# A change to a kernel

A Trainium2 kernel in Tile. Each change is traced through the code before it is run; then its result is given, and at the end why.

## The inputs

From the reference program:

~~~python
D_MODEL = 2048
BATCH = 1
SEQ = 256
DEPTH = 1
MEM_LEN = 256
RMS_EPS = 1e-6
MLSTM_HEADS = 4
MLSTM_WIDTH = D_MODEL // 2
MLSTM_V_DIM = MLSTM_WIDTH // MLSTM_HEADS
MLSTM_QK_DIM = MLSTM_V_DIM // 2
MLSTM_QK_WIDTH = MLSTM_HEADS * MLSTM_QK_DIM
MLSTM_CHUNK = 64
GATE_SOFTCAP = 15.0
RWKV_WIDTH = D_MODEL // 2
RWKV_HEAD = 64
RWKV_HEADS = RWKV_WIDTH // RWKV_HEAD
RWKV_DECAY_RANK = 64
RWKV_A_RANK = 64
RWKV_GATE_RANK = 160
RWKV_GN_EPS = 64e-5
MLSTM_COLS = (MLSTM_QK_WIDTH, MLSTM_QK_WIDTH, MLSTM_WIDTH, MLSTM_WIDTH, MLSTM_HEADS, MLSTM_HEADS)
RWKV_COLS = (RWKV_WIDTH, RWKV_WIDTH, RWKV_WIDTH, RWKV_DECAY_RANK, RWKV_A_RANK, RWKV_GATE_RANK)
MLSTM_TOTAL = sum(MLSTM_COLS)
RWKV_TOTAL = sum(RWKV_COLS)
GATE_TOTAL = 2 * D_MODEL
IN_COLS = MLSTM_TOTAL + RWKV_TOTAL + GATE_TOTAL
XATTN_HEADS = 4
XATTN_HEAD_DIM = 128
XATTN_WIDTH = XATTN_HEADS * XATTN_HEAD_DIM
D_FF = 4 * D_MODEL
CONV_WIDTH = 3
kernel_name = "hybrid_mlstm_rwkv7_gated_xattn_convffn"
~~~

The reference program's inputs, by name, type and shape:

~~~text
x: float32 [1, 256, 2048]
mem: float32 [1, 256, 2048]
mix_pre_norm: float32 [1, 2048]
w_in: float32 [1, 2048, 10536]
mlstm_b_i: float32 [1, 4]
mlstm_b_f: float32 [1, 4]
mlstm_head_norm: float32 [1, 1024]
rwkv_mu: float32 [1, 3360]
rwkv_w0: float32 [1, 1024]
rwkv_w_up: float32 [1, 64, 1024]
rwkv_a0: float32 [1, 1024]
rwkv_a_up: float32 [1, 64, 1024]
rwkv_g_up: float32 [1, 160, 1024]
rwkv_k_k: float32 [1, 1024]
rwkv_k_a: float32 [1, 1024]
rwkv_r_k: float32 [1, 16, 64]
rwkv_ln_g: float32 [1, 1024]
rwkv_ln_b: float32 [1, 1024]
w_branch_a: float32 [1, 1024, 2048]
w_branch_b: float32 [1, 1024, 2048]
w_mix_out: float32 [1, 2048, 2048]
mix_post_norm: float32 [1, 2048]
xattn_pre_norm: float32 [1, 2048]
mem_norm: float32 [1, 2048]
xattn_wq: float32 [1, 2048, 512]
xattn_wkv: float32 [1, 2048, 1024]
xattn_wo: float32 [1, 512, 2048]
xattn_post_norm: float32 [1, 2048]
ffn_pre_norm: float32 [1, 2048]
ffn_w_up: float32 [1, 2048, 16384]
ffn_conv_w: float32 [1, 3, 16384]
ffn_conv_b: float32 [1, 16384]
ffn_w_down: float32 [1, 8192, 2048]
ffn_post_norm: float32 [1, 2048]
~~~

## The kernel

This version passes the check below. Parts that the changes do not touch are left out, as marked.

~~~python
import math
from contextlib import ExitStack
import numpy as np
import concourse.bass as bass
import concourse.tile as tile
from concourse import mybir
F32 = mybir.dt.float32
F32R = mybir.dt.float32r
AF = mybir.ActivationFunctionType
ALU = mybir.AluOpType
AX = mybir.AxisListType
P = 128
D = 2048
S = 256
# ... lines 15 to 20 left out
_COLS = [
    ("mixg", 16), ("xg", 16), ("mg", 16), ("fg", 16), ("hn", 8), ("mu", 27),
    ("a0", 8), ("w0", 8), ("kk", 8), ("ka", 8), ("rk", 8), ("lng", 8), ("lnb", 8),
# ... lines 24 to 52 left out
class Spread:
# ... lines 54 to 71 left out
    def add(self, gen, chain=0, phase=0, back=False, ahead_of=None, free=False):
        s = {"gen": gen, "done": False, "gap": chain, "next": self.tick + phase, "free": free}
        if ahead_of in self.back:
            self.back.insert(self.back.index(ahead_of), s)
        else:
            (self.chains if chain else self.back if back else self.bulk).append(s)
        return s
# ... lines 79 to 95 left out
    def patience(self, s, n):
        for _ in range(n):
# ... lines 98 to 113 left out
def _layer(ctx, tc, nc, d, dbg):
    act, dve = Meter(nc.scalar, 200.0, 0.83), Meter(nc.vector, 70.0, 1.04)
    pool, pe, sp = nc.gpsimd, nc.tensor, nc.sync
    side = Spread(act, dve)
    cp = ctx.enter_context(tc.tile_pool(name="cp", bufs=1))
    wp = ctx.enter_context(tc.tile_pool(name="wp", bufs=4))
    mp = ctx.enter_context(tc.tile_pool(name="mp", bufs=1))
    pp = ctx.enter_context(tc.tile_pool(name="pp", bufs=4, space=bass.MemoryType.PSUM))
# ... lines 122 to 129 left out
    def C(name, tag, shape=None, dt=F32):
        return mp.tile(shape or [P, S], dt, tag=tag, bufs=1, name=name)
    def small(name, shape, bufs=2):
        return mp.tile(shape, F32, tag="sm_" + name, bufs=bufs, name=name)
    def acc(name, shape=None):
        return pp.tile(shape or [P, 512], F32, tag="acc", bufs=4, name=name)
    def aux(name, shape=None):
        return pp.tile(shape or [P, 512], F32, tag="aux", bufs=4, name=name)
    def mm(out, lhsT, rhs, start=True, stop=True):
        pe.matmul(out, lhsT, rhs, start=start, stop=stop, skip_group_check=True)
    def keep_warm(n):
        q = aux("warm", [P, P])
        for _ in range(n):
# ... lines 143 to 148 left out
    up = C("up", "bg0", [P, 1024])
    def pcol(n, i=0, w=1):
        return par[:, PC[n] + i:PC[n] + i + w]
    def ccol(n, w, o=0):
        return con[:, CC[n] + o:CC[n] + o + w]
    ident = ccol("id", 128)
    E2 = [slice(0, 64), slice(64, 128)]
# ... lines 156 to 162 left out
    bf = C("bf", "ysb0", [P, P])
    pool.memset(bf, 0.0)
    for e in range(2):
        pool.memset(bf[E2[e], e * 64:e * 64 + 64], 1.0)
    pool.tensor_copy(bones, bf)
    seg = C("seg", "m1")
# ... lines 169 to 172 left out
    def rstd_of(out, ss, n, eps=EPS):
        v = small("var", [P, 8])[:, 0:out.shape[1]]
        dve.tensor_scalar(v, ss, 1.0 / n, eps, op0=ALU.mult, op1=ALU.add)
# ... lines 176 to 179 left out
    def split(hi, lo, src):
        act.copy(hi, src)
        dve.tensor_sub(lo, src, hi)
    def split_gain(hi, lo, src, g):
        act.activation(hi, src, AF.Identity, scale=g)
        dve.scalar_tensor_tensor(lo, src, g, hi, op0=ALU.mult, op1=ALU.subtract)
    def bc(ap, n):
        return ap.unsqueeze(1).broadcast_to((ap.shape[0], n, ap.shape[1]))
    class Stat:
# ... lines 189 to 193 left out
        def start(self):
            self.acc = C(self.name, self.tag, [P, 2, S])
        def square(self):
            return C("sq", f"{self.sq}{self.n % 2}", [P, 2, S])
        def add(self, src):
            if self.n == 0:
                self.start()
                act.activation(self.acc, src, AF.Square)
            else:
                q = self.square()
                act.activation(q, src, AF.Square)
                dve.tensor_add(self.acc, self.acc, q)
            self.n += 1
        def fold(self):
            dve.tensor_add(self.acc[:, 0], self.acc[:, 0], self.acc[:, 1])
        def ones_of(self, vs, start=False, stop=False):
            if start:
                self.q = aux("stb", [P, S])
            for i, v in enumerate(vs):
                mm(self.q, ones.broadcast_to((P, P)), v, start=start and i == 0, stop=stop and i + 1 == len(vs))
        def last(self):
            self.rb = cp.tile([P, S], F32, tag="strb", bufs=1, name=self.name + "_b")
            act.activation(self.rb, self.q, AF.Ln, scale=1.0 / D, bias=epsc)
            act.activation(self.rb, self.rb, AF.Exp, scale=-0.5)
            self.done = True
        def column(self):
            q = aux("st", [P, 2])
# ... lines 221 to 224 left out
        def row(self):
            q = aux("stb", [P, S])
            for t in range(2):
                mm(q[:, t * P:(t + 1) * P], self.rc[:, t:t + 1].broadcast_to((P, P)), ident)
            return q
        def column_of_sums(self, n=1):
            self.fold()
            for _ in range(n):
# ... lines 233 to 235 left out
            for _ in range(n):
                yield
            self.done = True
        def early_column(self):
            self.fold()
            for _ in range(5):
# ... lines 242 to 249 left out
    def block(kind, srcs, xs, evac, before=None, cols=512, pool_=None, pre=None, bankwise=False, tail=0):
# ... lines 251 to 255 left out
    class Feed:
# ... lines 257 to 275 left out
                    r = wp.tile(list(s.shape), F32, tag="raw", bufs=4, name="raw")
# ... lines 277 to 288 left out
        def hi(self, upto):
            while self.ns <= min(upto, len(self.src) - 1):
                self.dma(self.ns)
                r = self.raw[self.ns]
                wh = self.staged("wh", r, self.ns)
                nc.scalar.copy(wh, r)
                self.st[self.ns] = [wh, None]
                self.ns += 1
        def first(self):
            r, wh, wl = self.raw.pop(0), self.staged("wh", self.src[0], 0), self.staged("wl", self.src[0], 0)
            nc.vector.tensor_copy(wh[:, 0], r[:, 0])
            for kj in range(2):
                x_split(0, kj)
                if kj:
                    nc.scalar.copy(wh[:, 1], r[:, 1])
                nc.vector.tensor_sub(wl[:, kj], r[:, kj], wh[:, kj])
            self.st[0] = [wh, wl]
            self.ns = self.nl = 1
        def lo(self, upto):
            self.hi(upto)
            while self.nl <= min(upto, len(self.src) - 1):
                r = self.raw.pop(self.nl)
                wl = self.staged("wl", r, self.nl)
                nc.vector.tensor_sub(wl, r, self.st[self.nl][0])
                self.st[self.nl][1] = wl
                self.nl += 1
    def halves(banks, wx, first, last, g):
        wh, wl, xh, xl = wx
        c = slice(g * S, (g + 1) * S)
        for t in range(2):
            o, r = banks[g][:, t], slice(t * P, t * P + P)
            mm(o, xh[:, r], wh[:, c], start=(first and t == 0), stop=False)
            mm(o, xl[:, r], wh[:, c], start=False, stop=False)
            mm(o, xh[:, r], wl[:, c], start=False, stop=last)
    def tm_products(o, t, c, wx, first, last):
        wh, wl, xh, xl = wx
        t = slice(t // P * P, t // P * P + P)
        c = slice(c, c + o.shape[1])
        mm(o, xh[:, t], wh[:, c], start=first, stop=False)
        mm(o, xl[:, t], wh[:, c], start=False, stop=False)
        mm(o, xh[:, t], wl[:, c], start=False, stop=last)
# ... lines 330 to 342 left out
    def run():
        order = visits()
        feed = Feed([("xv" if b is xv else b["kind"], s) for b, c0, c1 in order for s in b["srcs"][c0:c1]])
# ... lines 346 to 351 left out
        for b, c0, c1 in order:
            if c0 == 0:
# ... lines 354 to 359 left out
                for _ in range(n):
# ... lines 361 to 366 left out
                if b["bankwise"]:
                    b["apart"] = aux("fm", [P, S])
            banks, nm, k = b["banks"], b["cols"] // P, b["k"]
            nk = sum(s.shape[1] for s in b["srcs"])
            srcs, tail = b["srcs"][c0:c1], []
# ... lines 372 to 375 left out
            for ci, s in enumerate(srcs):
                if b["pre"]:
                    b["pre"](ci, feed)
# ... lines 379 to 384 left out
                wh, wl = feed.st.pop(i)
                for kj in range(s.shape[1]):
                    xh, xl = b["xs"](k) if kj else ahead
                    first, last = k == 0, k == nk - 1
                    if b["kind"] == "fm":
                        steps = []
                        for m in range(nm):
                            o = banks[m // 2][:, m % 2]
                            a, c = wh[:, kj, m * P:(m + 1) * P], wl[:, kj, m * P:(m + 1) * P]
# ... lines 394 to 404 left out
                    elif b is xv:
                        for g in range(2):
                            halves(banks, (wh[:, kj], wl[:, kj], xh, xl), first, last, g)
                    else:
                        for g, o in enumerate(banks):
                            n = o.shape[1]
                            tm_products(o, g * P * n // b["cols"], g * n % b["cols"], (wh[:, kj], wl[:, kj], xh, xl),
# ... lines 412 to 419 left out
            if nt:
# ... lines 421 to 430 left out
                for g, o in enumerate(banks):
                    if b["kind"] == "tm":
                        for si, (wh, wl, xh, xl) in enumerate(steps):
                            if b is xv:
                                halves(banks, (wh, wl, xh, xl), False, si == n - 1, g)
                            else:
                                tm_products(o, g * P * 512 // b["cols"], g * 512 % b["cols"], (wh, wl, xh, xl), False,
# ... lines 438 to 440 left out
                    else:
# ... lines 442 to 444 left out
                        for ti, (si, m) in enumerate(turns):
                            if g and ti == 2 * n - 2:
                                b["mid"](banks)
                            wh, wl, xh, xl = steps[si]
                            c = slice((g * 2 + m) * P, (g * 2 + m + 1) * P)
                            q = b["apart"] if g and m else o[:, m]
                            mm(q, wh[:, c], xh, start=ti == 0 or (bool(g and m) and si == 0), stop=False)
                            mm(q, wh[:, c], xl, start=False, stop=False)
                            mm(q, wl[:, c], xh, start=False, stop=si == n - 1)
# ... lines 454 to 472 left out
    def x_split(c, j):
        split_gain(hh[:, c * 2 + j], hl[:, c * 2 + j], xq[c][:, j], pcol("mixg", c * 2 + j))
# ... lines 475 to 479 left out
    def pre_r0(ci, feed):
        if ci == 0:
# ... lines 482 to 486 left out
        if ci + 3 < 8:
            x_piece(ci + 3)
        else:
            for c in range((ci - 5) * 2, (ci - 5) * 2 + 2):
                st0.add(xq[c])
        if ci == 4:
            sp.dma_start(con, d["con"])
    def pre_sm(ci, feed):
        if ci == 0:
            sp.dma_start(up[0:64], d["w_up"])
        if ci == 1:
            sp.dma_start(up[64:128], d["a_up"])
    M, tasks = {}, {}
    flip = [0]
    def PR():
        flip[0] += 1
        if flip[0] % 2:
            M["pr"] = C("pr", "bg1", [P, 2, 2, S])
        return M["pr"][:, 1 - flip[0] % 2]
    def shiftmix(out, pr, mi, rows=slice(0, P)):
        act.activation(out[rows], pr[rows], AF.Copy, scale=om[rows, mi:mi + 1])
        dve.scalar_tensor_tensor(out[rows, 1:S], pr[rows, 0:S - 1], pcol("mu", mi)[rows], out[rows, 1:S],
                                 op0=ALU.mult, op1=ALU.add)
    def statistic():
        dve.tensor_scalar(om, pcol("mu", 0, 27), -1.0, 1.0, op0=ALU.mult, op1=ALU.add)
        dve.tensor_scalar(oka, pcol("ka", 0, 8), -1.0, 1.0, op0=ALU.mult, op1=ALU.add)
# ... lines 513 to 516 left out
    def sm_evac(ps):
        s1, s2 = T2("smw"), C("smr", "mt1", [P, 2, 96])
        pool.memset(s2, 0.0)
        for t in range(2):
            r = st0.rc[:, t:t + 1]
            act.activation(s1[:, t], ps[t][:, 0:256], AF.Copy, scale=r)
            act.activation(s2[:, t, 0:36], ps[t][:, 256:292], AF.Copy, scale=r)
            act.activation(s2[:, t, 64:68], ps[t][:, 292:296], AF.Copy, scale=r)
        for _ in range(3):
            yield
        pr, p2 = aux("smT", [P, 2, S]), aux("smT", [P, S])
        for j in range(2):
            for t in range(2):
                pe.transpose(pr[:, j, t * P:(t + 1) * P], s1[:, t, j * P:(j + 1) * P], ident)
        for t in range(2):
            pe.transpose(p2[0:96, t * P:(t + 1) * P], s2[:, t], ident)
        wa, gl = C("wa", "m0"), T2("gl")
        gl0, gl1 = gl[:, 0], gl[:, 1]
        shiftmix(wa, pr[:, 0], 24)
        shiftmix(gl0, pr[:, 1], 25)
        yield
        shiftmix(gl1, p2, 26, slice(0, 32))
        R = [T2("rows") for _ in range(4)]
        M["rows"] = R
        tasks["gates"] = side.add(gates(), chain=1)
        act.copy(R[0][0:4, 0], p2[32:36])
        act.copy(R[0][0:4, 1], p2[64:68])
        act.activation(wa[0:64], wa[0:64], AF.Tanh)
        tasks["smr"] = side.add(sm_rest(wa, gl0, gl1), back=True)
        yield
    def sm_rest(wa, gl0, gl1):
        hid = [C("xw", "mt1", dt=F32R), C("xa", "mt0", dt=F32R)]
        uh, ul = U("uh", [P, 2, 1024], F32R), C("ul", "au0", [P, 1024], F32R)
        for i, h in enumerate(hid):
            act.copy(h[E2[i]], wa[E2[i]])
            dve.tensor_sub(h[E2[1 - i]], wa[E2[i]], h[E2[i]])
# ... lines 553 to 579 stand in the diff
        yield
    cols = cp.tile([P, 8, 4], F32, name="cols")
    enm = cp.tile([P, 2, 4], F32, name="enm")
    IS, YQ, YF = 6, 2, 2
    CI = {(0, 0): 0, (0, 1): 1, (0, 2): 2, (0, 3): 3, (1, 2): 4, (1, 3): 5}
    id4 = cp.tile([4, 4], F32R, name="id4")
    def gates():
        act.copy(id4, con[0:4, 0:4])
        RT = M["rows"]
        R = [RT[i // 2][0:4, i % 2] for i in range(8)]
        R4 = [r.rearrange("p (c t) -> p c t", c=4) for r in R]
        dve.tensor_scalar(R[0], R[0], pcol("bi")[0:4], None, op0=ALU.add)
        dve.tensor_scalar(R[1], R[1], pcol("bf")[0:4], None, op0=ALU.add)
        act.activation(RT[0][0:4], RT[0][0:4], AF.Tanh, scale=1.0 / CAP)
        yield
        tables("natural_log_exp_and_others")
        act.activation(R[2], R[1], AF.Exp, scale=-CAP)
        dve.tensor_scalar(R[0], R[0], CAP, None, op0=ALU.mult)
        dve.tensor_scalar(R[3], R[2], 1.0, None, op0=ALU.add)
# ... lines 599 to 603 left out
        dve.scalar_tensor_tensor(R[4], R[4], -1.0, R[5], op0=ALU.mult, op1=ALU.add)
        yield
        dve.tensor_tensor_scan(R[5], seg[0:4], R[4], 0.0, op0=ALU.mult, op1=ALU.add)
        dve.tensor_scalar(R[2], seg[0:4], 1.0, 1e30, op0=ALU.subtract, op1=ALU.mult)
# ... lines 608 to 628 left out
            for c in range(4):
                if c < dq:
                    dve.tensor_scalar(csr[dq][:, c], cl4[:, c], wsum[:, c, dq:dq + 1], None, op0=ALU.add)
                elif c < 2 * (dq // 2) + 2:
                    pool.tensor_copy(csr[dq][:, c], cl4[:, c])
            yield
        for _ in range(4):
            yield
        fl = lambda v: v.rearrange("p c t -> p (c t)")
        q8 = aux("gcol", [P, 8, 4])
        for i, (v, h) in enumerate(((cl4, 0), (csr[1], 0), (csr[2], 0), (csr[3], 0), (csr[2], 1), (csr[3], 1),
                                    (m4, 0), (m4, 1))):
            pe.transpose(q8[:, i], fl(v)[:, h * P:(h + 1) * P], con[0:4, 0:4])
        dve.tensor_copy(cols, q8)
        act.activation(enm, cols[:, 6:8], AF.Exp, scale=-1.0)
        yield
        pw = U("pw", [P, 4, 384])
        M["pw"] = pw
        g2 = T2("g2", dt=F32R)
# ... lines 648 to 659 stand in the diff
                    o = jt * 256 + dq * 64 - jt * 128
                    dve.tensor_scalar(pw[:, h, o:o + 64], q[:, j, dq * 64:(dq + 1) * 64], cols[:, ci, h:h + 1], 0.0,
                                      op0=ALU.subtract, op1=ALU.max)
                yield
        for h in range(4):
            act.activation(pw[:, h], pw[:, h], AF.Exp, scale=-1.0)
        for o in (0, 256):
            for e in range(2):
                v = pw[E2[e], :, o + e * 64:o + e * 64 + 64]
                dve.tensor_mul(v, v, bc(ccol("im", 64)[E2[e]], 4))
            pool.memset(pw[E2[1], :, o:o + 64], 0.0)
        yield
    pce = cp.tile([P, 8, 4], F32, name="pce")
    def r_evac(hf):
        def gen(ps):
            if hf == 0:
                yield from statistic()
                M["rr"] = U("rr")
# ... lines 678 to 686 left out
    def k_evac(hf):
        def gen(ps):
            if hf == 0:
                M["KR"] = big("KR", [P, 8, 4, 2, 64])
                M["BK"] = big("BK", [P, 8, 4, 2, 64])
            kr = M["BK"].rearrange("p a c s t -> p a (c s t)")
# ... lines 693 to 705 left out
    def k_group(p0):
        yield from side.patience(tasks["smr"], 60)
        KR, BK, at, lw, rr = M["KR"], M["BK"], M["at"], M["lw"], M["rr"]
        ss = slice(p0, p0 + 2)
# ... lines 710 to 715 left out
        else:
            kt = [C("kt", f"au{i}", [P, 2, 2, S]) for i in range(2)]
            k2, kk, nr, ep = (kt[i // 2][:, i % 2] for i in range(4))
        kr = BK.rearrange("p a c s t -> p a (c s t)")[:, ss, 0:S]
        f8 = lambda v: v.rearrange("p a (c t) -> p (a c) t", c=4)
        KR8, BK8 = (v[:, ss].rearrange("p a c s t -> p (a c) s t") for v in (KR, BK))
        cum = lw[:, ss]
        for j in range(2):
            dve.tensor_tensor_scan(cum[:, j], seg, cum[:, j], 0.0, op0=ALU.mult, op1=ALU.add)
        for j in range(2):
            act.activation(kk[:, j], kr[:, j], AF.Identity, scale=pcol("kk", p0 + j))
# ... lines 727 to 734 left out
        for j in range(2):
            act.activation(k2[:, j], at[:, p0 + j], AF.Identity, scale=pcol("ka", p0 + j), bias=oka[:, p0 + j:p0 + j + 1])
        dve.tensor_mul(kk, kk, nr)
        dve.tensor_mul(KR8[:, :, 1], f8(rr[:, ss]), f8(ep))
        dve.scalar_tensor_tensor(KR8[:, :, 0, 1:64], f8(kk)[:, :, 1:64], -1.0, f8(ep)[:, :, 0:63],
                                 op0=ALU.mult, op1=ALU.mult)
        dve.tensor_scalar(KR8[:, :, 0, 0], f8(kk)[:, :, 0], -1.0, None, op0=ALU.mult)
# ... lines 742 to 747 left out
        for e in range(2):
            dve.tensor_mul(BK8[E2[e], :, e], f8(kk)[E2[e]], f8(nr)[E2[e]])
            dve.tensor_mul(BK8[E2[e], :, 1 - e], f8(k2)[E2[e]], f8(nr)[E2[e]])
        yield
        for j in range(2):
            dve.scalar_tensor_tensor(rr[:, p0 + j], rr[:, p0 + j], pcol("rk", p0 + j), k2[:, j], op0=ALU.mult, op1=ALU.mult)
        yield
    def head_sums(name, v):
        h, l = T2("hsh", dt=F32R), T2("hsl", dt=F32R)
        yield
        split(h, l, v)
        for _ in range(4):
            yield
        q = aux(name, [P, 2, S])
        for j in range(2):
            mm(q[:, j], bones, h[:, j], stop=False)
            mm(q[:, j], bones, l[:, j], start=False)
        return q
    def inverses():
        yield from side.patience(tasks["k"], 60)
        KR, BK = M["KR"], M["BK"]
        flat = lambda v: v.rearrange("p a b -> p (a b)")
        L = C("L", "au0", [P, 32, 32])
        pool.memset(L, 0.0)
        pool.memset(flat(L)[:, 0:1024:33], 1.0)
# ... lines 773 to 784 stand in the diff
            dve.scalar_tensor_tensor(o, v[:, :, 32:64], ccol("bd", 1, 32), o, op0=ALU.mult, op1=ALU.add)
            yield
        A = C("A", "au1", [P, 32, 32])
        dve.transpose(flat(A), flat(comp))
        yield
        tmp = C("tmp", "bg0", [P, 1024])
        for j in range(31):
            n = j + 1, 31 - j
            o = tmp[:, 0:n[0] * n[1]].rearrange("p (r i) -> p r i", r=n[0])
            dve.tensor_tensor(o, L[:, 0:j + 1, j].unsqueeze(2).broadcast_to((P,) + n),
                              A[:, j, j + 1:32].unsqueeze(1).broadcast_to((P,) + n), op=ALU.mult)
            dve.tensor_add(L[:, 0:j + 1, j + 1:32], L[:, 0:j + 1, j + 1:32], o)
            if j % 2:
                yield
        M["cmt"] = U("cmt", [P, 2, 32, 32])
        dve.transpose(flat(M["cmt"][:, 0]), flat(L))
        Lt = C("Lt", "au1", [P, 32, 32])
        act.copy(Lt, L.rearrange("p c i -> p i c"))
        yield
# ... lines 804 to 807 left out
    def start_rwkv():
        if M.get("inv") and ("v", 0) in M and ("v", 1) in M and "r" not in tasks:
            tasks["r"] = side.add(rwkv(), chain=GAP, phase=4)
    def v_evac(hf):
        def gen(ps):
# ... lines 813 to 822 left out
            for _ in range(4):
                yield
            qs = [aux("vt", [P, 4, 128]) for _ in range(2)]
            for t in range(2):
                for j in range(4):
                    pe.transpose(qs[t][:, j], M["vT"][:, hf * 4 + j, t * P:(t + 1) * P], ident)
            for t in range(2):
                act.copy(M["vt"][:, t, hf * 512:(hf + 1) * 512], qs[t])
# ... lines 831 to 835 left out
    def bonus(hf):
        yield from side.patience(tasks["k"], 60)
        M["bv"] = M["vT"]
        for g in range(2):
            p0 = hf * 4 + g * 2
            q = yield from head_sums("bon", M["rr"][:, p0:p0 + 2])
            dve.tensor_mul(M["bv"][:, p0:p0 + 2], q, M["vT"][:, p0:p0 + 2])
# ... lines 843 to 845 left out
    def rwkv():
        KR, BK, vt, cmt = M["KR"], M["BK"], M["vt"], M["cmt"]
# ... lines 848 to 850 left out
        H = range(2)
        heads = [(hf, j, e) for hf in H for j in range(4) for e in H]
        bg = [C("bg", f"bg{hf}", [P, 2, 512]) for hf in H]
        bkt = [bg[hf][:, 0].rearrange("p (j t) -> p j t", j=4) for hf in H]
        gx = [C("gx", f"gx{hf}", [P, 512]) for hf in H]
        gr = [[v.rearrange("p (e j t) -> p e j t", e=2, j=4) for v in (bg[hf][:, 1], gx[hf])] for hf in H]
        au = [C("au", f"au{hf}", [P, 2, 2, 4, 64]) for hf in H]
        ab, uv = [v[:, 0] for v in au], [v[:, 1] for v in au]
        m0, m1 = [C("m", f"m{i}", [P, 2, 4, 32]) for i in H]
        quart = [[slice(e * 64 + b * 32, e * 64 + b * 32 + 32) for e in H] for b in H]
        mt = [C("mt", f"mt{hf}", [P, 4, 64]) for hf in H]
        ysb = [None, None]
        def gram(c, hf):
            qs = [aux("gram", [P, 4, 128]) for _ in H]
            for j in range(4):
                for e in H:
                    mm(qs[e][:, j], flat(BK[E2[e], hf * 4 + j, c]), flat(KR[E2[e], hf * 4 + j, c]))
            def evac():
                for e in H:
                    dve.tensor_mul(ab[hf][:, e], qs[e][:, :, 0:64], bc(sm, 4))
                    dve.tensor_mul(gr[hf][c % 2][:, e], qs[e][:, :, 64:128], bc(im, 4))
            return evac
        def turn(q, c, hf, js):
            for j in js:
                pe.transpose(q[:, j - js[0]], flat(BK[:, hf * 4 + j, c]), ident)
# ... lines 876 to 884 left out
        def values(c):
            for hf in H:
                v = vt[E2[c % 2], c // 2, hf * 512:(hf + 1) * 512].rearrange("p (j e v) -> p e j v", j=4, e=2)
                for e in H:
                    act.copy(uv[hf][E2[1 - e], e], v[:, e])
        def carried(c):
            for hf in H:
                for e in H:
                    act.copy(ab[hf][E2[e], e], KR[E2[e], hf * 4:hf * 4 + 4, c, 0])
                    act.copy(uv[hf][E2[e], e], T[hf][E2[e]])
        def quarter(name, c, js, more):
            q = aux(name, [P, 512])
# ... lines 897 to 899 left out
        def level1(q, v, more):
            for hf, j, e in heads:
                mm(v[quart[1][e], hf, j], ab[hf][quart[0][e], e, j, 32:64], m0[quart[0][e], hf, j])
            def evac():
                act.copy(m1[quart[1][0]], v[quart[1][0]])
                dve.tensor_copy(m1[quart[1][1]], v[quart[1][1]])
                if more:
                    act.copy(flat(bkt[1][:, 0:2]), q[:, 256:512])
# ... lines 908 to 918 left out
        for c in range(4):
            more = c < 3
            if c % 2 == 0:
                ysb = [C(f"ysb{hf}", f"ysb{hf}", [P, 8, 64]) for hf in H]
            q, v = quarter("lv2", c, (2, 3), more)
            x = aux("X", [P, 2, 4, 64])
            for hf, j, e in heads:
                r = slice(0, P) if c else E2[1 - e]
                mm(x[E2[e], hf, j], ab[hf][r, e, j], uv[hf][r, e, j])
# ... lines 928 to 932 left out
            for hf in H:
                for e in H:
                    r = quart[0][e]
                    dve.tensor_copy(mt[hf][r, :, 32:64], v[r, hf])
                    act.copy(uv[hf][E2[e], e], x[E2[e], hf])
            if more:
                act.copy(flat(bkt[1][:, 2:4]), q[:, 256:512])
# ... lines 940 to 948 left out
            q = aux("U", [P, 2, 4, 64])
            ev = []
            if more:
                qb = aux("bkt", [P, 4, 128])
                turn(qb, c, 0, (0, 1, 2, 3))
                ev.append(gram(c + 1, 1))
            for hf, j, e in heads:
                mm(q[E2[e], hf, j], mt[hf][E2[e], j], uv[hf][E2[e], e, j])
            for hf in H:
                act.copy(uv[hf][E2[0], 0], q[E2[0], hf])
                dve.tensor_copy(uv[hf][E2[1], 1], q[E2[1], hf])
            if more:
                act.copy(bkt[0], qb)
# ... lines 962 to 967 left out
            if more:
                lv1 = quarter("lv1", c + 1, (0, 1), c + 1 < 3)
                q = aux("Tn", [P, 2, 4, 64])
                for hf, j, e in heads:
                    mm(q[E2[e], hf, j], bkt[hf][:, j, e * 64:e * 64 + 64], uv[hf][:, e, j])
            qy = aux("Y", [P, 2, 4, 64])
            for hf, j, e in heads:
                mm(qy[E2[e], hf, j], gr[hf][c % 2][:, e, j], uv[hf][:, e, j], start=(hf == 0 and j == 0), stop=(c == 0))
            if c:
                for hf, j, e in heads:
                    mm(qy[E2[e], hf, j], KR[E2[e], hf * 4 + j, c, 1], T[hf][E2[e], j], start=False)
# ... lines 979 to 987 left out
            cr = E2[c % 2]
            for hf in H:
                ye = ysb[hf].rearrange("p (a b) v -> p b a v", b=2)
                for e in H:
                    act.copy(ye[cr, e], qy[E2[e], hf])
# ... lines 993 to 1004 left out
        tasks["hb"] = side.add(hb_split(), back=True)
    def norm(ysb, sqs):
        for hf, y in enumerate(ysb):
            mean = small("gm", [P, 8])
            dve.tensor_reduce(mean, y, axis=AX.X, op=ALU.add)
            dve.tensor_scalar(mean, mean, -1.0 / 64, None, op0=ALU.mult)
# ... lines 1011 to 1014 left out
        for hf in range(2):
# ... lines 1016 to 1020 left out
        for hf, y in enumerate(ysb):
            dve.tensor_mul(y, y, rs[hf].unsqueeze(2).broadcast_to((P, 8, 64)))
        yield
    def turned(tt, ysb):
        for hf in range(2):
            side.need(tasks["bon", hf])
        qs = [aux("yT", [P, 4, 128]) for _ in range(2)]
        for hf, y in enumerate(ysb):
            for j in range(4):
                pe.transpose(qs[hf][:, j], y[:, j * 2:j * 2 + 2].rearrange("p a b -> p (a b)"), ident)
        for hf in range(2):
            for j in range(4):
                p = hf * 4 + j
                o = M["bv"][:, p, tt * P:(tt + 1) * P]
                dve.scalar_tensor_tensor(o, qs[hf][:, j], pcol("lng", p), o, op0=ALU.mult, op1=ALU.add)
        yield
    def q_evac(i):
        def gen(ps):
# ... lines 1039 to 1042 left out
            for g in range(2):
# ... lines 1044 to 1046 left out
                else:
                    dve.scalar_tensor_tensor(o, ps[g], 128 ** -0.5, bc(st0.rb, 2), op0=ALU.mult, op1=ALU.mult)
                yield
            if i == 1:
                side.need(tasks["gates"])
                for h2 in range(2):
                    qs = [aux("sc", [P, 384]) for _ in range(2)]
                    for h in (h2 * 2, h2 * 2 + 1):
                        for jt in range(2):
                            mm(qs[h % 2][:, jt * 256:jt * 256 + 256 - jt * 128], qk[:, 4 + h, jt * 128:(jt + 1) * 128],
                               qk[:, h, jt * 128:256])
                    for h in (h2 * 2, h2 * 2 + 1):
                        dve.tensor_mul(M["pw"][:, h], M["pw"][:, h], qs[h % 2])
# ... lines 1060 to 1069 left out
    def o_evac(n):
        def gen(ps):
# ... lines 1072 to 1074 left out
            for t in range(2):
                act.activation(M["so"][:, t, n * 512:(n + 1) * 512], ps[t], AF.Sigmoid, scale=st0.rc[:, t:t + 1])
            yield
            if n == 1:
                tasks["ml"] = side.add(mlstm(), chain=6)
# ... lines 1080 to 1083 left out
    def mlstm():
# ... lines 1085 to 1088 left out
        for t in range(2):
            js = [0] if t == 0 else [0, 1]
            qd = aux("den", [P, 4])
# ... lines 1092 to 1096 left out
            qn = [aux("num", [P, 2, 256]) for _ in range(2)]
            for h in range(4):
                for i, jt in enumerate(js):
# ... lines 1100 to 1115 left out
            for h in range(4):
                o = so[:, t, h * 256:(h + 1) * 256]
                dve.scalar_tensor_tensor(o, qn[h // 2][:, h % 2], r[:, h:h + 1], o, op0=ALU.mult, op1=ALU.mult)
# ... lines 1119 to 1121 left out
        for k4 in range(2):
            qs = [aux("haT", [P, 2, S]) for _ in range(2)]
            for j in range(4):
                for t in range(2):
                    k = k4 * 4 + j
                    pe.transpose(qs[j // 2][:, j % 2, t * P:(t + 1) * P], so[:, t, k * P:(k + 1) * P], ident)
            for j in range(4):
                k = k4 * 4 + j
                split_gain(ha[0][:, k], ha[1][:, k], qs[j // 2][:, j % 2], pcol("hn", k))
            yield
    def hb_split():
        need_ha()
        gl0, gl1 = M["gl"]
        gup = [C("gup", f"au{i}", [P, 2, 512]) for i in range(2)]
        for i, w in enumerate(gup):
            sp.dma_start(w[:, 0], d["g_up"][0:128, i * 512:i * 512 + 512])
            sp.dma_start(w[0:32, 1], d["g_up"][128:160, i * 512:i * 512 + 512])
        hb = [U(f"hb{i}", dt=F32R) for i in range(2)]
        M["hb"] = hb
        gs, g3 = T2("gs", dt=F32R), C("g3", "m0", dt=F32R)
        split(gs[:, 0], gs[:, 1], gl0)
        act.copy(g3[0:32], gl1[0:32])
        dve.tensor_sub(g3[32:64], gl1[0:32], g3[0:32])
# ... lines 1145 to 1151 stand in the diff
                split(wh[:, 0], wl, w[:, 0])
                act.copy(wh[0:32, 1], w[0:32, 1])
                dve.tensor_sub(wh[64:96, 1], w[0:32, 1], wh[0:32, 1])
# ... lines 1155 to 1173 stand in the diff
            M["sg", i, cb] = sg
            for g in range(2):
                dve.tensor_mul(sg[g], ps[g], bc(st0.rb, 2))
                act.activation(sg[g], sg[g], AF.Sigmoid)
                yield
        return gen
    def br_evac(i, cb):
        def gen(ps):
            sg = M["sg", i, cb]
            if cb == 0 and i == 0:
                M["pa"] = [U("pa0"), U("pa1")]
            if cb == 0 and i == 1:
                M["mg"] = [big("mgh", dt=F32R), big("mgl", dt=F32R)]
            for g in range(2):
                s2 = slice(cb * 4 + g * 2, cb * 4 + g * 2 + 2)
                pa = M["pa"][cb // 2][:, (cb % 2) * 4 + g * 2:(cb % 2) * 4 + g * 2 + 2]
                if i == 0:
                    dve.tensor_mul(pa, ps[g], sg[g])
                else:
                    dve.tensor_mul(sg[g], ps[g], sg[g])
                    dve.tensor_add(sg[g], sg[g], pa)
                    split(M["mg"][0][:, s2], M["mg"][1][:, s2], sg[g])
                yield
        return gen
    def y_evac(b, st, key, gname):
        def gen(ps):
# ... lines 1200 to 1202 left out
            def carry(g, js=(0, 1), src=None):
                for j in js:
                    m = (b % 2) * 4 + g * 2 + j
                    act.activation(z[:, m], ps[g][:, j] if src is None else src, AF.Copy, scale=pcol(gname, b * 4 + g * 2 + j))
# ... lines 1207 to 1213 left out
    def y_last(b, st, key, gname):
        def carry(src, m):
            act.activation(M[key][b // 2][:, (b % 2) * 4 + m], src, AF.Copy, scale=pcol(gname, b * 4 + m))
# ... lines 1217 to 1219 left out
        def mid(ps):
            M["sql"] = C("sql", "bg0", [P, 2, S])
# ... lines 1222 to 1237 left out
    class Residual:
        def __init__(self, st, key, st2, hi, lo, gname, early):
# ... lines 1240 to 1242 left out
            self.task = side.add(self.run(), chain=2 if early else 0)
        def run(self):
            st, key, hi, lo, gname = self.a
            z, xr = M[key], M["xr"]
            for _ in range(10):
# ... lines 1248 to 1257 left out
            def parts(i, js=(0, 1)):
                for j in js:
                    k = i * 2 + j
                    act.activation(hi[:, k], part(xr, i)[:, j], AF.Identity, scale=pcol(gname, k))
                for j in js:
                    k = i * 2 + j
                    dve.scalar_tensor_tensor(lo[:, k], part(xr, i)[:, j], pcol(gname, k), hi[:, k],
                                             op0=ALU.mult, op1=ALU.subtract)
# ... lines 1266 to 1268 left out
            def add(i):
                dve.tensor_add(part(xr, i), part(xr, i), part(z, i))
            if self.early:
                yield
            a, x = part(z, 0), part(xr, 0)
# ... lines 1274 to 1283 left out
            for i in range(1, 8):
# ... lines 1285 to 1292 left out
                if self.early:
                    self.st2.add(part(xr, i - 1))
                    if i == 7:
                        self.st2.add(part(xr, 7))
                        self.stats = side.add(self.st2.early_column(), chain=1, free=True)
                elif i == 6:
                    self.stats = side.add(self.squares(), chain=1)
                yield
        def squares(self):
            for i in range(8):
                self.st2.add(part(M["xr"], i))
                yield
            for _ in range(2):
                yield
            yield from self.st2.finish(2)
        def wait(self, n):
            for _ in range(n):
# ... lines 1310 to 1321 left out
    for hf in range(2):
        block("fm", W("w_in", 2 + hf), xs0, k_evac(hf))
    for hf in range(2):
# ... lines 1325 to 1334 left out
    def need_hb():
        side.need(tasks["r"])
        side.need(tasks["hb"])
    sty = Stat("sty")
    stm = Stat("stm", "ysb0")
    def mem_prep():
        M["mh"], M["ml"] = hT("mh"), hT("ml")
        ts = []
        for c in range(10):
            if c % 2 == 0 and c < 8:
                ts.append(C("mem", f"bg{c // 2 % 2}", [P, 4, S]))
                sp.dma_start(ts[c // 2], d["mem"][:, c * 2:c * 2 + 4])
            if c >= 2:
                t = ts[c // 2 - 1][:, c % 2 * 2:c % 2 * 2 + 2]
                for j in range(2):
                    k = c * 2 - 4 + j
                    split_gain(M["mh"][:, k], M["ml"][:, k], t[:, j], pcol("mg", k))
# ... lines 1352 to 1354 left out
    def start_mem():
        tasks["mem"] = side.add(mem_prep(), chain=3)
    def gated(i, cb, before):
        xs = lambda k: (M[("ha", "hb")[i]][0][:, k], M[("ha", "hb")[i]][1][:, k])
# ... lines 1359 to 1370 left out
    def load_x():
        M["xr"] = [U("xr0"), U("xr1")]
        for i in range(2):
            sp.dma_start(M["xr"][i], d["x"][:, i * 8:i * 8 + 8])
# ... lines 1375 to 1388 left out
    def kx_evac(ps):
        M["kT"] = [T2("kT") for _ in range(2)]
# ... lines 1391 to 1393 left out
    def qx_evac(ps):
        M["qT"] = [T2("qT") for _ in range(2)]
        for g in range(2):
            act.copy(M["qT"][g], ps[g])
        tasks["sm"] = side.add(stagger([softmax(h) for h in range(4)]), chain=1, free=True)
        yield
    def vx_half(ps, g):
        if g == 0:
            M["xv"] = C("xv", "bg0", [P, 2, 512])
# ... lines 1403 to 1407 left out
        live, left = [], list(gens)
# ... lines 1409 to 1423 left out
    def softmax(h):
        qT, kT = M["qT"], M["kT"]
        q = aux("xsc", [P, 2, S])
# ... lines 1427 to 1432 left out
        if h == 0:
            yield from M["res"].wait(4)
            M["spr"] = C("spr", "bg1", [P, 2, 2, S])
            M["sx"] = small("sx", [P, 2, 2], bufs=1)
            for i, sc in enumerate((128 ** -0.5, -128 ** -0.5)):
                dve.tensor_scalar(M["sx"][:, i], stx.rc, sc, None, op0=ALU.mult)
# ... lines 1439 to 1442 left out
        for t in range(2):
            act.activation(pr[:, t], q[:, t], AF.Exp, scale=sx[:, 0, t:t + 1], bias=mx[:, t:t + 1], accum_out=ps_[:, t:t + 1])
        dve.reciprocal(ps_, ps_)
        for t in range(2):
            dve.tensor_scalar(pr[:, t], pr[:, t], ps_[:, t:t + 1], None, op0=ALU.mult)
        for _ in range(3):
            yield
        q = aux("xpT", [P, 2, S])
        for t in range(2):
            for mt in range(2):
                pe.transpose(q[:, mt, t * P:(t + 1) * P], pr[:, t, mt * P:(mt + 1) * P], ident)
        if h % 2 == 0:
            M["pTs", h // 2] = C("pT", f"au{h // 2}", [P, 2, 2, S])
        M["pT", h] = M["pTs", h // 2][:, h % 2]
        act.copy(M["pT", h], q)
        yield
    def xo():
        M["oT"] = U("oT", [P, 2, 4, S], F32R)
        for h2 in range(2):
            q = aux("xo", [P, 2, S])
            for j in range(2):
                h = h2 * 2 + j
                for mt in range(2):
                    mm(q[:, j], M["xv"][:, mt, h * P:(h + 1) * P], M["pT", h][:, mt], start=(mt == 0), stop=(mt == 1))
            split(M["oT"][:, 0, h2 * 2:h2 * 2 + 2], M["oT"][:, 1, h2 * 2:h2 * 2 + 2], q)
# ... lines 1468 to 1477 left out
        after, mid, gen = y_last(b, st3, "z2", "xpostg")
# ... lines 1479 to 1482 left out
    def start_ffn():
        M["cv"] = C("cv", "ysb0", [P, 4, P])
# ... lines 1485 to 1491 left out
            M["ac"].append(big("ac") if n < 2 else U("ac"))
        return M["ac"][k // 16][:, k % 16] if k < 32 else M["ac"][2 + (k - 32) // 8][:, (k - 32) % 8]
    def fu_evac(b):
        def gen(ps):
            us = [C("us", f"bg{g}", [P, 2, S]) for g in range(2)]
            tt = [[C("tg", f"m{j}") for j in range(2)], [C("tu", f"mt{j}") for j in range(2)]]
            cv = M["cv"]
            def base(i):
                for j in range(2):
                    f = i * 64 + b * 2 + j
                    act.activation(tt[i][j], us[i][:, j], AF.Identity, scale=cv[:, 2, f:f + 1], bias=cv[:, 3, f:f + 1])
            def taps(i):
                for j in range(2):
                    f = i * 64 + b * 2 + j
                    o, u = tt[i][j], us[i][:, j]
                    dve.scalar_tensor_tensor(o[:, 1:S], u[:, 0:S - 1], cv[:, 1, f:f + 1], o[:, 1:S],
                                             op0=ALU.mult, op1=ALU.add)
                    dve.scalar_tensor_tensor(o[:, 2:S], u[:, 0:S - 2], cv[:, 0, f:f + 1], o[:, 2:S],
# ... lines 1510 to 1516 stand in the diff
            dve.tensor_mul(us[1], ps[1], bc(stf.rb, 2))
            yield
            base(1)
            taps(0)
            yield
            for j in range(2):
                act.activation(tt[0][j], tt[0][j], AF.Gelu_apprx_tanh)
            taps(1)
            yield
            for j in range(2):
                dve.tensor_mul(actile(b * 2 + j), tt[0][j], tt[1][j])
            yield
        return gen
    def fu_xs(b):
        def xs(k):
            if b == 31 and k == 12:
                asplit(0)
                asplit(2)
# ... lines 1535 to 1537 left out
    for b in range(32):
        fu = block("fm", W("w_fu", b), fu_xs(b), fu_evac(b),
              before=start_ffn if b == 0 else None, pool_=aux if b == 2 else acc)
# ... lines 1541 to 1543 left out
    def asplit(k):
        if k not in M["as"]:
            n = k // 2
            if k == 126:
                a = C("as", "bg0", [P, 1024], F32R)
# ... lines 1549 to 1552 left out
            for j in range(2):
                split(a[:, j], b_[:, j], actile((k + j) % 64))
                M["as"][k + j] = (a[:, j], b_[:, j])
        return M["as"][k]
    def ax(n):
        def xs(k):
            kk = n * 64 + k
            if kk == 58:
                side.need(fu["task"])
            if kk == 24:
                load_gain()
            if kk == 80:
                tables("natural_log_exp_and_others")
            if k % 2 == 0:
                asplit(kk)
                if kk + 2 < 128 and (k < 62 or n == 0):
                    asplit(kk + 2)
            return M["as"].pop(kk)
        return xs
    def x_tokens():
        M["xt"] = []
# ... lines 1574 to 1586 stand in the diff
    def fd_evac(n):
        def gen(ps):
            if n:
                z = mp.tile([P, 2, 1024], F32, tag="hT", bufs=2, name="z3")
            else:
                z = U("z3", [P, 2, 1024])
            M["z3", n] = z
            if n == 0:
                M["ssq"], M["rco"] = small("ssq", [P, 2, 4], bufs=1), small("rco", [P, 2], bufs=1)
            ssq, rco = M["ssq"], M["rco"]
            def squares(g):
                jk = T2("jk", [P, 512])
                act.activation(jk, ps[g], AF.Square, accum_out=ssq[:, g // 2, n * 2 + g % 2:n * 2 + g % 2 + 1])
            def gain(g):
                c = slice(g % 2 * 512, g % 2 * 512 + 512)
                dve.tensor_mul(z[:, g // 2, c], ps[g], M["gain"][:, n * 1024 + c.start:n * 1024 + c.stop])
            def before_last(t):
                ss = M["sso"] = small("sso", [P, 1], bufs=2)
                dve.tensor_reduce(ss, ssq[:, t, 0:3], axis=AX.X, op=ALU.add)
                dve.tensor_scalar(ss, ss, 1.0 / D, EPS, op0=ALU.mult, op1=ALU.add)
            def finish(t):
                r = rco[:, t:t + 1]
                act.activation(r, ssq[:, t, 3:4], AF.Ln, scale=1.0 / D, bias=M["sso"])
                act.activation(r, r, AF.Exp, scale=-0.5)
            def result(t, c):
                f = slice(c % 2 * 512, c % 2 * 512 + 512)
                x, z_ = M["xt"][c // 2][:, t, f], M["z3", c // 2][:, t, f]
                if t and c == 0:
                    diag = C("diag", "ysb0", [P, P])
                    act.activation(diag, ident, AF.Copy, scale=rco[:, t:t + 1])
                    mm(M["sum"], diag, z_, start=False)
                    act.copy(x, M["sum"])
                else:
                    dve.scalar_tensor_tensor(x, z_, rco[:, t:t + 1], x, op0=ALU.mult, op1=ALU.add)
# ... lines 1621 to 1640 left out
            M["sum"] = aux("sum")
            mm(M["sum"], ident, M["xt"][0][:, 1, 0:512], stop=False)
# ... lines 1643 to 1649 left out
    for n in range(2):
        block("tm", W("w_fd", n), ax(n), fd_evac(n), cols=1024, pool_=acc if n else aux,
# ... lines 1652 to 1669 left out
def prepare(i):
# ... lines 1671 to 1694 left out
    put("lnb", _ptile(f["rwkv_ln_b"][0]))
# ... lines 1696 to 1730 left out
~~~

## The check

Each version is built for the chip and then run in the instruction-level simulator with its race detector on. The run must end, and the outputs must be finite and agree with the reference within bounds. A version can fail by a data race, a semaphore race, a deadlock, NaN or inf, wrong values, a read of memory that it has not written, or a refusal by the build. The simulator fills memory that was never written with NaN and refuses most reads of bytes that still belong to an earlier tile. Tile gives a tile its slot at its first write; tiles of one tag take their slots in the order in which the code first writes them, while other ready work may be reordered; a deadlock over slots is found when the kernel is built. The race detector takes semaphore waits and drains, with what follows from them, as order. Queue order serves between TensorE's matmuls and transposes, except in the row-tile case below; on another engine it does not order a compute instruction's write after an earlier compute instruction's read, whatever the distance. It also counts as data races, when nothing orders them, two engines on one PSUM bank and 32-partition quadrant, reads included; two matmuls from different row tiles of one tiling mode into one bank and quadrant; and two Pool instructions in which different Q7 cores both read or both write the same 16 partitions, the cores being counted from each operand's start partition. A wait on an engine's compute instruction covers its earlier compute instructions. Most reads of SBUF or PSUM bytes last written under another tensor's name are refused, padding included.

## Change 1, to the kernel above

~~~diff
--- before.py
+++ after.py
@@ -553,27 +553,32 @@
             act.copy(uh[E2[i], i], up[E2[i]])
             yield
             act.copy(uh[E2[1 - i], i], up[E2[i]])
-            dve.tensor_sub(ul[E2[i]], up[E2[i]], uh[E2[i], i])
-            yield
+            yield
+        ud = C("ud", "au1", [P, 1024], F32R)
+        act.copy(ud, up)
+        yield
+        dve.tensor_sub(ul, up, ud)
+        yield
         outs = [("lw", "w0"), ("at", "a0")]
         for name, bias in outs:
             M[name] = U(name)
         for _ in range(4):
             yield
-        for p2 in range(4):
-            qs = [aux("zwa", [P, 2, S]) for _ in range(2)]
-            cs = [slice((p2 * 2 + j) * P, (p2 * 2 + j + 1) * P) for j in range(2)]
+        for p4 in range(2):
+            qs = [[aux("zwa", [P, 2, S]) for _ in range(2)] for _ in range(2)]
+            cs = [slice((p4 * 4 + j) * P, (p4 * 4 + j + 1) * P) for j in range(4)]
             for i in range(2):
-                for j in range(2):
-                    mm(qs[i][:, j], uh[:, i, cs[j]], hid[i], start=(j == 0), stop=False)
-            for j in range(2):
+                for j in range(4):
+                    mm(qs[j // 2][i][:, j % 2], uh[:, i, cs[j]], hid[i], start=(j % 2 == 0), stop=False)
+            for j in range(4):
                 for i in range(2):
-                    mm(qs[i][:, j], ul[E2[i], cs[j]], hid[i][E2[i]], start=False)
-            for i, (name, bias) in enumerate(outs):
-                for j in range(2):
-                    p = p2 * 2 + j
-                    act.activation(M[name][:, p], qs[i][:, j], AF.Sigmoid, bias=pcol(bias, p))
-                yield
+                    mm(qs[j // 2][i][:, j % 2], ul[E2[i], cs[j]], hid[i][E2[i]], start=False)
+            for j2 in range(2):
+                for i, (name, bias) in enumerate(outs):
+                    for j in range(2):
+                        p = p4 * 4 + j2 * 2 + j
+                        act.activation(M[name][:, p], qs[j2][i][:, j], AF.Sigmoid, bias=pcol(bias, p))
+                    yield
         act.activation(gl0, gl0, AF.Sigmoid)
         act.activation(gl1[0:32], gl1[0:32], AF.Sigmoid)
         M["gl"] = gl0, gl1
@@ -648,12 +653,13 @@
         split(g2[0:4, 0], g2[0:4, 1], R[6])
         for _ in range(4):
             yield
-        for h2 in range(2):
-            q = aux("gbc", [P, 2, S])
+        qs = [aux("gbc", [P, 2, S]) for _ in range(2)]
+        for h2, q in enumerate(qs):
             for j in range(2):
                 sel = id4[:, h2 * 2 + j:h2 * 2 + j + 1].broadcast_to((4, P))
                 mm(q[:, j], sel, g2[0:4, 0], stop=False)
                 mm(q[:, j], sel, g2[0:4, 1], start=False)
+        for h2, q in enumerate(qs):
             for j in range(2):
                 h = h2 * 2 + j
                 for (jt, dq), ci in CI.items():
@@ -773,12 +779,14 @@
         comp = C("comp", "bg0", [P, 32, 32])
         for hc in range(4):
             hf, c0 = hc // 2, hc % 2 * 2
-            q = aux("gramA", [P, 2, 4, 64])
-            for ci in range(2):
-                for j in range(4):
-                    for e in range(2):
-                        p = hf * 4 + j
-                        mm(q[E2[e], ci, j], KR[E2[e], p, c0 + ci, 0], BK[E2[e], p, c0 + ci, e])
+            if hc % 2 == 0:
+                qs = [aux("gramA", [P, 2, 4, 64]) for _ in range(2)]
+                for c in range(4):
+                    for j in range(4):
+                        for e in range(2):
+                            p = hf * 4 + j
+                            mm(qs[c // 2][E2[e], c % 2, j], KR[E2[e], p, c, 0], BK[E2[e], p, c, e])
+            q = qs[hc % 2]
             o = comp[:, :, hc * 8:hc * 8 + 8].rearrange("p s u -> p u s")
             v = q.rearrange("p a j s -> p (a j) s")
             dve.tensor_scalar(o, v[:, :, 0:32], ccol("bd", 1), None, op0=ALU.mult)
@@ -1145,7 +1153,7 @@
         act.copy(g3[64:96], gl1[0:32])
         yield
         yield
-        for p2 in range(4):
+        for p2 in range(0, 4, 2):
             if p2 % 2 == 0:
                 w = gup[p2 // 2]
                 wh, wl = C("gwh", "bg0", [P, 2, 512], F32R), C("gwl", "bg1", [P, 512], F32R)
@@ -1155,19 +1163,22 @@
                 act.copy(wh[32:64, 1], w[0:32, 1])
                 for _ in range(4):
                     yield
-            s2 = slice(p2 * 2, p2 * 2 + 2)
-            q = aux("zg", [P, 2, S])
-            for j in range(2):
-                c = slice(p2 % 2 * 256 + j * P, p2 % 2 * 256 + j * P + P)
-                mm(q[:, j], wh[:, 0, c], gs[:, 0], stop=False)
-                mm(q[:, j], wh[:, 0, c], gs[:, 1], start=False, stop=False)
-                mm(q[:, j], wl[:, c], gs[:, 0], start=False, stop=False)
-                mm(q[:, j], wh[0:96, 1, c], g3[0:96], start=False)
-            for j in range(2):
+            qs = [aux("zg", [P, 2, S]) for _ in range(2)]
+            for j in range(4):
+                c = slice(j * P, j * P + P)
+                q = qs[j // 2][:, j % 2]
+                mm(q, wh[:, 0, c], gs[:, 0], stop=False)
+                mm(q, wh[:, 0, c], gs[:, 1], start=False, stop=False)
+                mm(q, wl[:, c], gs[:, 0], start=False, stop=False)
+                mm(q, wh[0:96, 1, c], g3[0:96], start=False)
+            for j in range(4):
                 p = p2 * 2 + j
-                dve.scalar_tensor_tensor(M["bv"][:, p], M["bv"][:, p], pcol("lnb", p), q[:, j], op0=ALU.add, op1=ALU.mult)
-            split(hb[0][:, s2], hb[1][:, s2], M["bv"][:, s2])
-            yield
+                dve.scalar_tensor_tensor(M["bv"][:, p], M["bv"][:, p], pcol("lnb", p), qs[j // 2][:, j % 2],
+                                         op0=ALU.add, op1=ALU.mult)
+                if j % 2:
+                    s2 = slice(p - 1, p + 1)
+                    split(hb[0][:, s2], hb[1][:, s2], M["bv"][:, s2])
+                    yield
     def gate_evac(i, cb):
         def gen(ps):
             sg = [T2("sg") for _ in range(2)]
@@ -1510,7 +1521,7 @@
                                              op0=ALU.mult, op1=ALU.add)
             if b == 0:
                 yield from M["res"].wait(30)
-                side.add(x_tokens(), chain=8)
+                side.add(x_tokens(), chain=16)
             dve.tensor_mul(us[0], ps[0], bc(stf.rb, 2))
             yield
             base(0)
@@ -1574,13 +1585,14 @@
         for f in range(4):
             if f % 2 == 0:
                 M["xt"].append(U("xt", [P, 2, 1024]))
+            qs = [aux("xt", [P, 4, P]) for _ in range(2)]
             for t in range(2):
-                q = aux("xt", [P, 4, P])
                 for j in range(4):
                     k = f * 4 + j
-                    pe.transpose(q[:, j], M["xr"][k // 8][:, k % 8, t * P:(t + 1) * P], ident)
-                act.copy(M["xt"][f // 2][:, t, f % 2 * 512:f % 2 * 512 + 512], q.rearrange("p a b -> p (a b)"))
-                yield
+                    pe.transpose(qs[t][:, j], M["xr"][k // 8][:, k % 8, t * P:(t + 1) * P], ident)
+            for t in range(2):
+                act.copy(M["xt"][f // 2][:, t, f % 2 * 512:f % 2 * 512 + 512], qs[t].rearrange("p a b -> p (a b)"))
+            yield
     def load_gain():
         M["gain"] = mp.tile([P, D], F32, tag="hT", bufs=2, name="gain")
         sp.dma_start(M["gain"], d["fpg"].partition_broadcast(P))
~~~

### Trace

1. The diff, in order.
- sm_rest, split: the per-half `ul` subtraction becomes a full-tile pair through a new tile `ud` (tag `au1`, 4 KiB per partition). Two yields are added.
- sm_rest, products: 4 trips of 2 `aux` tiles become 2 trips of 4 `aux` tiles.
- gates: both `gbc` tiles are written before either is read.
- inverses: `gramA` is written two tiles at a time, at hc 0 and 2.
- hb_split: 4 trips of one `zg` tile become 2 trips (p2 = 0, 2) of two tiles.
- fu_evac and x_tokens: the gap goes from 8 to 16, with two `xt` banks per trip and one yield instead of two.

2. `ud`: does `ul` hold the same bytes? Old: `ul[E2[i]] = up[E2[i]] - uh[E2[i], i]`, where `uh[E2[i], i]` is an ACT copy of `up[E2[i]]` into F32R. New: `ud` is an ACT copy of all of `up` into F32R, and `ul = up - ud`. For i=0 and i=1 each half gives the same rounded value and the same difference. `up` is filled by two DMAs, `up[0:64]` and `up[64:128]`, so all 128 partitions are written. All three operands of the subtraction start at partition 0. The RAW from ACT to DVE on `ud` is tracked by Tile.

3. `ud`'s slot: tag `au1` has one slot. The printed users of that tag, and of its 4 KiB size, are `kt` in k_group, `A` and `Lt` in inverses, `au` in rwkv ([P,2,2,4,64] = 1024 floats), and `gup` and `pT` later. k_group begins with `side.patience(tasks["smr"], 60)` and reads `lw`, which sm_rest makes; inverses and rwkv follow it. The slot does not grow. `ud` is released after one subtraction that reads only `up` and `ud`, so it is unlikely to hold up a later user. An earlier `au1` tile in the omitted lines, perhaps a statistic's square, cannot be seen; no printed line shows one live here.

4. zwa indices. p4=0: `cs` covers columns 0 to 511, j=0..3 goes to `qs[j//2][i][:, j%2]`; p4=1 covers 512 to 1023. The reads use p = p4*4 + j2*2 + j, so p=0,1 read qs[0], p=2,3 read qs[1], and the last trip ends at p=7. The bias is `pcol(bias, p)`. Each p is met once per name, which matches the old p2*2+j.

5. zwa written-bits: bank qs[0][0] gets j=0 with start, then j=1 without. The Trainium skill's PSUM page says that a `first_mm` clears the whole bank over the quadrants written, and that a later matmul without it overwrites where the bit is clear. So j=1 overwrites its own columns, and the `ul` matmuls then add in both halves. Per bank the start occurs once (`j % 2 == 0`), before anything else in that bank. Bank qs[1][i] starts at j=2 likewise. No start clears an open group.

6. zwa row tiles: `ul[E2[i]]` has K=64 at partition 0 or 64, so i picks the row tile. Do two row tiles meet in one bank? i=0 writes only `qs[..][0]` and i=1 only `qs[..][1]`, which are different tiles and so different banks. They never share a bank and quadrant.

7. Could four `aux` tiles at once close a cycle? The tag has `bufs=4`, and all four first writes come with no yield between. Each tile's matmuls need `uh`, `ul` and `hid`, and each tile's release needs only its own two Sigmoids; no tile waits on another of the four. If a foreign tile holds one slot, the fourth first write waits. No fifth tile is needed for any release. The trip p4=1 takes its slots after the reads of p4=0 on ACT, which Tile orders.

8. gates: `qs` are two banks. In one bank j=0 runs start then add, and only then does j=1 start; j=0's group has ended, so clearing its bits loses nothing. The reads loop over `(h2, q)` with h = h2*2+j as before. The name `qs` has no printed later use in the generator with an old meaning. The DVE reads need `cols`, made earlier from `q8`, so neither bank waits on a later aux tile.

9. inverses: hc=0 (hf=0) writes c=0..3: c=0,1 go to qs[0], c=2,3 to qs[1], at `c % 2`. hc=1 reads qs[1], formerly c0=2 with ci=0,1: the same. hc=2 (hf=1) makes new tiles with p=4..7, and hc=3 reads qs[1]. Row tile e writes partitions `E2[e]`, so the two row tiles use disjoint quadrants of a bank. All products use the default start and nothing accumulates. DVE reads qs[0] after its matmuls; PE writes to qs[1] are in another bank, and the next pair gets one of these two slots only after its release.

10. hb_split: p2=0 uses `gup[0]`, p2=2 uses `gup[1]`. Old column start `p2 % 2 * 256 + j * P` over two trips gives 0,128,256,384; new `j * P` gives the same. p runs 0..3 and 4..7. Each half runs its start and three adds before the next half starts, so the bank clear is harmless. After p=1, `s2` = 0..2; after p=3, 2..4; last, 6..8, each split following both of its updates. `gwh`/`gwl` of trip 2 wait for trip 1's matmuls through tags bg0 and bg1. The yields per half remain 4+2.

11. x_tokens: k = f*4+j is unchanged, as is the destination slice by t and f. `U("xt")` at f=2 comes 2×16 ticks in, formerly 4×8, so `xr` and `xt` hold slots for about the same span. At b=2 the fu banks are `aux` tiles: two for [P,2,S] each, plus two `xt` make four. Each `xt` frees by one ACT copy that needs no further aux tile. The `fd` block with four aux banks comes far later.

12. Timing: sm_rest alone gains two yields; inverses, gates, and hb_split keep theirs. `tasks["smr"]` is reached by patience and by data dependence, so a delay changes only speed.

13. Weighed: indices, start flags, row tiles and slots all agree. The riskiest new access is the four-bank zwa group, closed by `start=(j % 2 == 0)` and by each bank seeing one i only. What remains is the unseen earlier use of `au1` and slot pressure on `aux`. The forecast is that the version passes.

Verdict before the run: it passes the check (chance of passing: 83 in 100).

### Result

The version deadlocked.

~~~text
DeadlockException: Deadlock detected!
Tile wh_1299 (needed by I-1300, InstTensorCopy from kernel.py::294) is waiting for a slot of tag 'wh' (without tag= or offset=, a tile's tag is its name) of pool 'wp' (bufs=4); all of that tag's slots are held by wh_1086, wh_1127, wh_1185, wh_1219.
Tile gbc_1260 (needed by I-1265, InstMatmult from kernel.py::139) is waiting for a slot of tag 'aux' of pool 'pp' (bufs=4); all of that tag's slots are held by gbc_1259, zwa_1238, zwa_1239, zwa_1240.
Tile raw_1349 (needed by I-1350, InstDMACopy from kernel.py::277) is waiting for a slot of tag 'raw' (without tag= or offset=, a tile's tag is its name) of pool 'wp' (bufs=4); all of that tag's slots are held by raw_1131, raw_1189, raw_1223, raw_1303.
If the tiles on a line above must be live at the same time, raise bufs= for their tag or give some of them another tag.
  line 1739, in kernel: with tile.TileContext(nc) as tc:
~~~

## Trying a fix

Step 7 claims that no fifth tile is needed, but it counts `zwa` alone. The message has `gbc_1260` waiting, with `gbc_1259` and three `zwa` tiles in the four `aux` slots. One number before `zwa_1238` is the first bank. Sixteen matmuls and two Sigmoids then fill 1241 to 1258, so `gates` writes its pair at the first `yield` among the Sigmoid pairs. The remaining six Sigmoids are traced later, evidently after I-1300, the `nc.scalar.copy(wh, r)` that waits for a `wh` slot. The `wh` and `raw` lines fit a cycle: weight slots need matmuls behind I-1265, I-1265 needs an `aux` slot, and that slot needs Sigmoids behind I-1300. The four-bank `zwa` trip set it off. Moving its yields would not do: `gates` keeps its pair over yields, and 4 + 2 exceeds 4. A repair must hold `zwa` to two banks; the pair in `gates` can stay. The printed pairs in `inverses` and `hb_split` hold one unread bank over a yield, and `x_tokens` none.

~~~diff
--- before.py
+++ after.py
@@ -565,19 +565,18 @@
         for _ in range(4):
             yield
-        for p4 in range(2):
-            qs = [[aux("zwa", [P, 2, S]) for _ in range(2)] for _ in range(2)]
-            cs = [slice((p4 * 4 + j) * P, (p4 * 4 + j + 1) * P) for j in range(4)]
+        for p2 in range(4):
+            qs = [aux("zwa", [P, 2, S]) for _ in range(2)]
+            cs = [slice((p2 * 2 + j) * P, (p2 * 2 + j + 1) * P) for j in range(2)]
             for i in range(2):
-                for j in range(4):
-                    mm(qs[j // 2][i][:, j % 2], uh[:, i, cs[j]], hid[i], start=(j % 2 == 0), stop=False)
-            for j in range(4):
+                for j in range(2):
+                    mm(qs[i][:, j], uh[:, i, cs[j]], hid[i], start=(j == 0), stop=False)
+            for j in range(2):
                 for i in range(2):
-                    mm(qs[j // 2][i][:, j % 2], ul[E2[i], cs[j]], hid[i][E2[i]], start=False)
-            for j2 in range(2):
-                for i, (name, bias) in enumerate(outs):
-                    for j in range(2):
-                        p = p4 * 4 + j2 * 2 + j
-                        act.activation(M[name][:, p], qs[j2][i][:, j], AF.Sigmoid, bias=pcol(bias, p))
-                    yield
+                    mm(qs[i][:, j], ul[E2[i], cs[j]], hid[i][E2[i]], start=False)
+            for i, (name, bias) in enumerate(outs):
+                for j in range(2):
+                    p = p2 * 2 + j
+                    act.activation(M[name][:, p], qs[i][:, j], AF.Sigmoid, bias=pcol(bias, p))
+                yield
         act.activation(gl0, gl0, AF.Sigmoid)
         act.activation(gl1[0:32], gl1[0:32], AF.Sigmoid)
~~~

When `gates` writes its pair, at most one `zwa` bank still has untraced reads, which makes three. When `sm_rest` writes its pair, at most two `gbc` banks are open, which makes four. Both fit the four `aux` slots. Indices, start flags and the use of `ud` stay sound. No slot is spare at the peak, so an unseen third user could still close a cycle. The pairs in `inverses` and `hb_split`, which the first deadlock hid, carry a similar risk. Chance of passing: 72 in 100.

The patched version passed the check.

The pass confirms that two-bank `zwa` trips end the deadlock; the `gbc`, `gramA`, `zg` and `xt` pairs and `ud` stay. The patch gives up the four-bank `zwa` grouping only. It does not show which queue link closed the cycle. Nor does it bear out the "must" in "A repair must hold `zwa` to two banks", since no other repair was run. "evidently after I-1300", "No slot is spare at the peak" and the 4 + 2 count rest partly on left-out code or on an interleaving not run. A simulator pass settles nothing about the chip.

## Why change 1 failed

The rule that decides the case: Tile frees a slot only when all accesses to its tile have run, and, by the check's text, one tag's tiles are first written in code order. Before the change, `zwa` took two `aux` slots and `gates` one at a time, so by the printed yields these two tasks had at most three `aux` tiles at once with reads not yet issued. After it, three unread `zwa` banks met a `gbc` pair, which makes five. The message gives the three waits; it gives neither the queue links between them nor what holds up the reads of `gbc_1259` on VectorE.

On a chip. The build stops while the instructions are being ordered, so no program exists and nothing reaches a chip.

The trace in hindsight. Step 7 went wrong. It says "each tile's release needs only its own two Sigmoids; no tile waits on another of the four" and "No fifth tile is needed for any release". It asked only whether a foreign tile might delay the fourth `zwa`, not what a foreign tile issued after a `yield` would meet.

`tasks["gates"] = side.add(gates(), chain=1)` and `tasks["smr"] = side.add(sm_rest(wa, gl0, gl1), back=True)` show the two running side by side, yet step 8 checked the two `gbc` banks alone. Adding four and two against `bufs=4`, then following ScalarE and TensorE through the `wh` copies, would have shown the risk. Step 13's "indices, start flags, row tiles and slots all agree" is false for the slots; its closing mention of "slot pressure on `aux`" named the right risk but did not count it. Step 12's "a delay changes only speed" does not follow either: an added `yield` also moves where other tasks' first writes fall in the code order, and slots are taken in that order.

To carry over. When a generator among interleaved tasks takes more slots of a shared tag at once, count at each `yield` the tiles whose readers are not yet issued, add what a neighbouring task first-writes there, and follow the engine queues that hold those readers.
